# A change to a kernel

A Trainium2 kernel in raw Bass. Each change is traced through the code before it is run; then its result is given, and at the end why.

## The inputs

From the reference program:

~~~python
D_MODEL = 1024
BATCH = 1
SEQ = 1024
DEPTH = 1
CTX_LEN = 256
GRID_W = 64
HEAD_DIM = 128
N_HEADS_GDN = 4
N_HEADS_RET = 4
W_GDN = N_HEADS_GDN * HEAD_DIM
W_RET = N_HEADS_RET * HEAD_DIM
MIX_WIDTH = W_GDN + W_RET
IN_COLS = 4 * W_GDN + 4 * N_HEADS_GDN + 4 * W_RET
CONV_K = 5
CHUNK = 64
D_FF = ((8 * D_MODEL + 3 * 256 - 1) // (3 * 256)) * 256
ROPE_THETA = 10000.0
ROPE_SEQ_PAIRS = 16
ROPE_ROW_PAIRS = 24
ROPE_COL_PAIRS = 24
HALF = HEAD_DIM // 2
NORM_EPS = 1e-6
HEAD_DIM_2 = 64
ROPE_BASE = 10000.0
EPS = 1e-6
BLK = 128
A_HEADS = 8
A_KV_HEADS = 2
WINDOW = 128
SSM_HEADS = 16
SSM_HEADDIM = 64
SSM_INNER = SSM_HEADS * SSM_HEADDIM
SSM_GROUPS = 2
SSM_STATE = 128
SSM_CONV = 3
SSM_CHUNK = 128
SSM_BC = SSM_GROUPS * SSM_STATE
SSM_XBC = SSM_INNER + 2 * SSM_BC
C_HEADS = 8
C_KV_HEADS = 2
D_FF_2 = 2816
FFN_CONV = 3
A_Q_W = A_HEADS * HEAD_DIM_2
A_KV_W = A_KV_HEADS * HEAD_DIM_2
C_Q_W = C_HEADS * HEAD_DIM_2
C_KV_W = C_KV_HEADS * HEAD_DIM_2
def setup_inputs(seed=0):
    out = dict(first_inputs(seed))
    for name, value in second_inputs(seed + 1).items():
        if name != "x":
            out[name + "_2"] = value
    return out
def setup_inputs(seed=0):
    import zlib
    import numpy as np
    out = dict(_drawn_inputs(seed))
    spreads = {}
    factors = {'gdn_norm_g': 3.543,
     'ret_norm_g': 3.171,
     'ctx_2': 5.016,
     'norm1_2': 4.718,
     'norm2_2': 3.719,
     'a_sink_2': 8.0,
     'ssm_conv_b_2': 8.0,
     'ssm_D_2': 8.0,
     'ssm_norm_2': 7.468,
     'c_q_norm_2': 8.0,
     'c_k_norm_2': 8.0,
     'ffn_conv_b_2': 8.0}
    for name, (base, spread) in spreads.items():
        noise = np.random.default_rng([zlib.crc32(name.encode()), seed]).standard_normal(out[name].shape)
        drawn = base * np.exp(spread * noise) if base else spread * noise
        out[name] = jnp.asarray(drawn.astype(out[name].dtype))
    for name, factor in factors.items():
        out[name] = (out[name] * factor).astype(out[name].dtype)
    return out
~~~

## The kernel

This version passes the check below. Parts that the changes do not touch are left out, as marked.

~~~python
import numpy as np
D, CT, NL, TT = 1024, 256, 1024, 1280
NC, CX = 10, 2
DFF = 2816
NF = DFF // 128
LAT = [(0, 512), (512, 512)]
ALL = [(0, 256), (256, 512), (768, 512)]
EPS = 1e-6
QS = 128 ** -0.5
def const_tables():
    p = np.arange(128)
    i, j = p[:, None], p[None, :]
# ... lines 13 to 32 left out
    off, at = {}, 0
# ... lines 34 to 73 left out
    off, at = {}, 0
# ... lines 75 to 81 left out
def build(nc, io, out):
# ... lines 83 to 85 left out
    AF, OP = mybir.ActivationFunctionType, mybir.AluOpType
# ... lines 87 to 106 left out
        def after(self, *key):
            return self.sem, self.at.get(key, 0) if counting[0] else self.at[key]
        def now(self):
            return self.sem, self.n
# ... lines 111 to 128 left out
        def after(self, *key):
            return self.s.after(self.name, *key)
        def now(self):
            return self.s.now()
# ... lines 133 to 141 left out
        def then_inc(self, sem, by):
            return self
# ... lines 144 to 146 left out
        def wait_ge(self, sem, v):
            if counting[0] or v <= 0:
                return
            if self.met.get(sem.name, 0) < v:
                self.met[sem.name] = v
                self.q.wait_ge(sem, v)
        def matmul(self, o, l, r, start=True, stop=True):
            return Counted() if counting[0] else self.q.matmul(o, l, r, start=start, stop=stop)
# ... lines 155 to 158 left out
        def activation(self, o, i, f, **k):
            return Counted() if counting[0] else self.q.activation(o, i, f, **k)
        def ln_exp_table(self):
            if not counting[0]:
                self.q.preload_act_table_set("natural_log_exp_and_others")
# ... lines 164 to 166 left out
        def tensor_tensor(self, o, a, b, op):
            return Counted() if counting[0] else self.q.tensor_tensor(o, a, b, op)
        def tensor_scalar(self, o, a, s1, s2, *ops):
            return Counted() if counting[0] else self.q.tensor_scalar(o, a, s1, s2, *ops)
        def stt(self, o, a, s, b, op0, op1):
            return Counted() if counting[0] else self.q.scalar_tensor_tensor(o, a, s, b, op0, op1)
# ... lines 173 to 184 left out
        def dma_start(self, o, i):
            return Counted() if counting[0] else self.q.dma_start(o, i)
# ... lines 187 to 191 left out
        def take(self, *key):
            i = len(self.order)
            assert self.place.setdefault(key, i) == i, key
            self.order.append(key)
            return self.bufs[i % len(self.bufs)]
        def freed(self, *key):
            i = self.place[key] - len(self.bufs)
            if i < 0:
                return self.left_by(self.prior, self[key])
            return self.free.get(self.order[i], []) if counting[0] else self.free[self.order[i]]
# ... lines 202 to 212 left out
        def give(self, key, *evs):
            self.free[key] = list(evs)
# ... lines 215 to 228 left out
        for st in stages:
# ... lines 230 to 235 left out
    NSLOT = 2
    slots = Ring([sb(f"wslot{i}", [8 * 256]) for i in range(NSLOT)])
    slot_in = [Sem(f"w{i}", 16) for i in range(NSLOT)]
    sqr = Ring([sb(f"sq{i}", [512]) for i in range(3)])
    bank = [ctx.enter_context(nc.psum_tensor(f"bank{i}", [128, 512], f32)) for i in range(8)]
# ... lines 241 to 245 left out
    def P(n, a=0, b=None):
        o, e = poff[n]
        return par[:, o + a:(e if b is None else o + b)]
    ident, ones = C("ident"), C("ones")
    def eps(times):
        i = (1, 64, 128).index(times)
        return C("eps", i, i + 1)
    hs = [slice(x * 128, (x + 1) * 128) for x in range(4)]
# ... lines 254 to 260 left out
        for ev in slots.freed(*key):
            e.wait_ge(*ev)
        for j, (w, k0, nk, c0, wd, at) in enumerate(parts):
            src = w[k0 * 128:(k0 + nk) * 128, c0:c0 + wd].rearrange("(t p) m -> p t m", p=128)
            e.dma_start(v[:, 0:nk, at:at + wd], src).then_inc(slot_in[i](*key, j, j == len(parts) - 1), 16)
    def loaded(*key, parts=1):
        return slot_in[slots.place.get(key, 0) % NSLOT].after(*key, parts - 1, True)
# ... lines 268 to 284 left out
        def act(self, e):
            e.activation(self.scv[:, :, 0], P(self.cname), AF.Silu).then_inc(self.st.act("sc0"), 1)
            e.activation(self.scv[:, :, 1], P(self.xname), AF.Silu).then_inc(self.st.act("sc"), 1)
# ... lines 288 to 312 left out
                e.tensor_copy(self.rows[g % 2], banks[self.nm, g][0:2, 0:256]).then_inc(st.dve("row", g), 1)
# ... lines 314 to 335 left out
        def pool(self, e, n):
            for t in n:
                if t == 0:
                    self.fetch(e, 0)
                    self.fetch(e, 1)
                if t + 2 < len(self.todo):
                    self.fetch(e, t + 2)
                v = self.aw[t][:, :].rearrange("p (k m) -> p k m", m=128)
                e.wait_ge(*self.aw_in[t % 3].after(t))
                ada, _, w = self.todo[t]
                e.tensor_tensor(v, v, ada.scv[:, :, w].unsqueeze(2).to_broadcast([128, 8, 128]), OP.mult).then_inc(self.st.pool("p", t), 1)
# ... lines 347 to 360 left out
        def pe(self, e, t):
            t -= 1
            if 0 <= t < len(self.todo):
                b = self.bk.take("ada", t)
                for ev in self.bk.freed("ada", t):
                    e.wait_ge(*ev)
                e.wait_ge(*self.st.dve.after("r", t))
                e.matmul(b[:, 0:1], self.acc[t][:, :], ones[:, 0:1]).then_inc(self.st.pe("c", t), 1)
                self.acc.give((t,), self.st.pe.now())
    class Rms:
        def __init__(self, st, nm, x, nk, rngs, inv, rstd, banks, first=0, ring=sqr, adder=None):
# ... lines 372 to 379 left out
        def square(self, e, n0, n, ks=range(8)):
# ... lines 381 to 385 left out
        def root(self, e, n0, n):
            r = self.rstd[:, n0:n0 + n]
            e.wait_ge(*self.st.pe.after(self.nm, "sum", n0, self.nk - 1))
            e.activation(r, self.banks[self.nm, n0][:, 0:n], AF.Ln, scale=self.inv, bias=eps(1)).then_inc(self.st.act(self.nm, "ln", n0), 1)
            self.banks.give((self.nm, n0), self.st.act.now())
            e.wait_ge(*self.st.act.now())
            e.activation(r, r, AF.Exp, scale=-0.5).then_inc(self.st.act(self.nm, "rs", n0), 1)
# ... lines 393 to 400 left out
        def adds(self, e, ks=range(1, 8)):
            for n0, n in self.rngs:
                for k in ks:
                    sq, was = self.ring[self.nm, n0, k][:, 0:n], self.ring[self.nm, n0, k - 1][:, 0:n]
                    e.wait_ge(*self.st.act.after(self.nm, "sq", n0, k))
                    e.wait_ge(*(self.adder.after(self.nm, "sq", n0, k - 1) if k > 1 else self.st.act.after(self.nm, "sq", n0, 0)))
                    e.tensor_tensor(sq, sq, was, OP.add).then_inc(self.adder(self.nm, "sq", n0, k), 1)
# ... lines 408 to 423 left out
        def dve(self, e, i):
            st, gs, (n0, n), w = self.st, self.gs, self.rngs[i], self.which[i]
            e.wait_ge(*st.dve.after(self.nm, "gs", w))
            for k in range(0, 8, 2):
                a = self.h(k, n0, n)
                e.wait_ge(*self.units[n0, k].after(self.nm, "u", n0, k))
                e.tensor_scalar(a, a, gs[:, w * 8 + k:w * 8 + k + 1], self.shift(k, w), OP.mult, OP.add).then_inc(st.dve(self.nm, "h", n0, k), 1)
        def act(self, e, i):
            (n0, n), w = self.rngs[i], self.which[i]
            e.wait_ge(*self.st.dve.after(self.nm, "gs", w))
            for k in range(1, 8, 2):
                a = self.h(k, n0, n)
                e.wait_ge(*self.units[n0, k].after(self.nm, "u", n0, k))
                e.activation(a, a, AF.Identity, scale=self.gs[:, w * 8 + k:w * 8 + k + 1], bias=self.shift(k, w)).then_inc(self.st.act(self.nm, "h", n0, k), 1)
# ... lines 438 to 462 left out
        def act(e):
            e.ln_exp_table()
            e.wait_ge(*d.after(nm, "abs"))
            e.activation(ex, ex, AF.Exp, scale=-1.0).then_inc(a(nm, "exp"), 1)
            e.wait_ge(*d.after(nm, "u"))
            e.activation(q, u, AF.Ln).then_inc(a(nm, "ln"), 1)
# ... lines 469 to 484 left out
    row = sb("row", [512])
# ... lines 486 to 498 left out
        n0, n = ALL[i]
# ... lines 500 to 566 left out
        for n0, n in ALL:
# ... lines 568 to 633 left out
        for ev in bk_p.freed("kk", c):
# ... lines 635 to 710 left out
            e.tensor_tensor(R2[:, :, j + 1:16, 0:w], R2[:, :, j + 1:16, 0:w], t, OP.add).then_inc(d("row", B, j), 1)
# ... lines 712 to 795 left out
        at = (6 + CT if m < 4 else 2 if n0 == 0 else 6) + n0
# ... lines 797 to 800 left out
        for n0, n in ALL:
# ... lines 802 to 851 left out
                product(e, b[:, 0:n], [(wtile(s, k, m % 2 * 128), h1(k, n0, n)) for k in range(8)]).then_inc(gp.pe("mm", m, n0), 1)
# ... lines 853 to 882 left out
        for n0, n in ALL:
# ... lines 884 to 1090 left out
        for ev in gp.ends() + [hs_out.after("out"), ks_out.after("out")]:
# ... lines 1092 to 1109 left out
    def gs_pe(e):
# ... lines 1111 to 1145 left out
        def ks(s):
# ... lines 1147 to 1299 left out
                e.tensor_copy(o[:, :], b[:, :]).then_inc(gs.dve("S", s, d), 1)
# ... lines 1301 to 1401 left out
    class Gate:
        def __init__(self, nm, col, h, y, gname, there, ready):
            self.st, self.nm, self.col, self.h, self.y, self.gname, self.there, self.ready = Stage(nm), nm, col, h, y, gname, there, ready
            self.sq = sb("sq" + nm, [4 * NL])
# ... lines 1406 to 1413 left out
        def act(self, e):
# ... lines 1415 to 1420 left out
            def root(x):
                rst = self.rsts.take("r", x)
                for ev in self.rsts.freed("r", x):
                    e.wait_ge(*ev)
                e.ln_exp_table()
                for n0, n in LAT:
                    e.wait_ge(*st.pe.after("norm", x, n0))
                    e.activation(rst[:, n0:n0 + n], self.bk["norm", x, n0][:, 0:n], AF.Ln, scale=1.0 / 128, bias=eps(1)).then_inc(st.act("ln", x, n0), 1)
                    self.bk.give(("norm", x, n0), st.act.now())
                for n0, n in LAT:
                    e.wait_ge(*st.act.after("ln", x, n0))
                    e.activation(rst[:, n0:n0 + n], rst[:, n0:n0 + n], AF.Exp, scale=-0.5).then_inc(st.act("rs", x, n0), 1)
# ... lines 1433 to 1461 left out
                    product(e, b[:, 0:n], [(wtile(s, k, m % 2 * 128), self.h(k, CT + n0, n)) for k in range(8)]).then_inc(st.pe("mm", m, n0), 1)
# ... lines 1463 to 1498 left out
    gg1.bk, gg1.tiles = bk_r, at1
# ... lines 1500 to 1516 left out
        for i, (n0, n) in enumerate([ALL[1], ALL[2], ALL[0]]):
# ... lines 1518 to 1576 left out
            product(e, b[:, 0:n], [(wtile(s, k, m % 2 * 128), hb(k, n0, n)) for k in range(8)]).then_inc(rp.pe("mm", *t), 1)
# ... lines 1578 to 1670 left out
            e.tensor_tensor(rp_dst(*t), rtmp[t[:3]][:, 0:n], tn[:, 0:n], OP.add).then_inc(rp.dve("sum", *t), 1)
# ... lines 1672 to 1695 left out
    rs = Stage("rs", rp)
# ... lines 1697 to 1758 left out
                e.tensor_copy(nxt[:, :], b[:, :]).then_inc(rs.dve("S", c, d), 1)
# ... lines 1760 to 1816 left out
    def rg_pe(e):
        barrier(e, rs)
        for x in range(4):
            for n0, n in LAT:
# ... lines 1821 to 1823 left out
                e.matmul(b[:, 0:n], ones, yl[:, gg2.at(x, n0, n)]).then_inc(rg.pe("mean", x, n0), 1)
        gg2.pe(e)
    def rg_dve(e):
        barrier(e, rs)
        for x in range(4):
            for n0, n in LAT:
                a = gg2.at(x, n0, n)
                e.wait_ge(*rg.pe.after("mean", x, n0))
                e.stt(yr[:, a], bk_g["mean", x, n0][:, 0:n], -1.0 / 128, yl[:, a], OP.mult, OP.add).then_inc(rg.dve("c", x, n0), 1)
# ... lines 1833 to 1839 left out
        for i, (n0, n) in enumerate(ALL[1:]):
# ... lines 1841 to 1844 left out
    class Split:
        def __init__(self, nm, n=2):
            self.ring = Ring([(sb(f"{nm}h{i}", [1024], f32r), sb(f"{nm}l{i}", [1024], f32r)) for i in range(n)])
        def parts(self, key, nk):
            return [t[:, 0:nk * 128].rearrange("p (t m) -> p t m", m=128) for t in self.ring[key]]
        def act(self, e, st, key, wkey, nk, m, nparts, before=()):
            self.ring.take(*key)
            for ev in self.ring.freed(*key):
                e.wait_ge(*ev)
            for ev in before:
                e.wait_ge(*ev)
            src = slots[wkey][:, :].rearrange("p (t m) -> p t m", m=256)[:, 0:nk, m:m + 128]
            e.wait_ge(*loaded(*wkey, parts=nparts))
            e.activation(self.parts(key, nk)[0], src, AF.Copy).then_inc(st.act("cut", *key), 1)
        def dve(self, e, st, key, wkey, nk, m, last):
            src = slots[wkey][:, :].rearrange("p (t m) -> p t m", m=256)[:, 0:nk, m:m + 128]
            hv, lv = self.parts(key, nk)
            e.wait_ge(*st.act.after("cut", *key))
# ... lines 1863 to 1870 stand in the diff
            ws = slice(k * 128, (k + 1) * 128)
            xh, xl = xs(k)
            e.matmul(o, wh[:, ws], xh, start=k == 0, stop=False)
            e.matmul(o, wh[:, ws], xl, start=False, stop=False)
            i = e.matmul(o, wl[:, ws], xh, start=False, stop=k == nk - 1)
        return i
# ... lines 1877 to 1881 left out
    def spread_row(e, rc, n0, n, b):
        for c in range(n // 128):
            i = e.matmul(b[:, hs[c]], rc[:, n0 // 128 + c:n0 // 128 + c + 1].to_broadcast([128, 128]), ident)
        return i
    class SumSq:
        def __init__(self, nm, x, rc, there):
            self.st, self.x, self.rc, self.there = Stage(nm, sums[0].st if sums else None), x, rc, there
            sums.append(self)
        def act(self, e, k, n0, n):
            sq = sqr.take(self, n0, k)
            for ev in sqr.freed(self, n0, k):
                e.wait_ge(*ev)
# ... lines 1894 to 1921 stand in the diff
            return self.st.pe.after("row", n0)
    class SumSq2(SumSq):
        def pe_tile(self, e, k, n0, n):
            if k == 0 and n0 == 0:
                e.wait_ge(*fn.dve.after("g2"))
                e.matmul(bank[6][:, 0:16], ident, C("offF", 112, 128), start=True, stop=False).then_inc(self.st.pe("zero"), 1)
            e.wait_ge(*self.st.act.after("sq", n0, k))
            for c in range(4):
                at = (n0 // 128 + c) * 2
                i = e.matmul(bank[6][:, at:at + 2], sqr[self, n0, k][:, hs[c]], gf2[:, k * 2:k * 2 + 2], start=False, stop=k == 7 and at == 14)
            i.then_inc(self.st.pe("sum", n0, k), 1)
            sqr.give((self, n0, k), self.st.pe.now())
    class OutProj:
        def __init__(self, nm, w, y, x, gate, sp2):
            self.st, self.nm, self.w, self.y, self.x, self.gate = Stage(nm), nm, w, y, x, gate
# ... lines 1937 to 1947 left out
        def act(self, e):
            for k in range(8):
                for n0, n in LAT:
                    e.activation(self.yh[:, k * NL + n0:k * NL + n0 + n], self.y(k, n0, n), AF.Copy).then_inc(self.st.act("y", k, n0), 1)
                if k == 0:
                    self.cut_act(e, 0)
            for j in range(8):
                if j < 7:
                    self.cut_act(e, j + 1)
                for n0, n in LAT:
                    self.sp2.act(e, j, n0, n)
            self.sp2.act_root(e)
        def dve(self, e, x_ready, prep=lambda e, j: None):
            for k in range(8):
                for n0, n in LAT:
                    a = slice(k * NL + n0, k * NL + n0 + n)
                    e.wait_ge(*self.st.act.after("y", k, n0))
                    e.tensor_tensor(self.yl[:, a], self.y(k, n0, n), self.yh[:, a].bitcast(f32), OP.subtract).then_inc(self.st.dve("y", k, n0), 1)
# ... lines 1966 to 1977 left out
        def pe(self, e):
            todo = [(j, n0, n) for j in range(8) for n0, n in LAT]
            for i, (j, n0, n) in enumerate(todo):
                b = self.bk.take("mm", self.nm, j, n0)
                for ev in self.bk.freed("mm", self.nm, j, n0):
                    e.wait_ge(*ev)
                e.wait_ge(*self.st.dve.after("cut", self.nm, j))
                wh, wl = self.split.ring[self.nm, j]
                product3(e, b[:, 0:n], wh, wl, lambda k: self.xs(k, n0, n), 8,
                         lambda k: [self.st.dve.after("y", k, n0)]).then_inc(self.st.pe("mm", j, n0), 1)
                if n0:
                    self.split.ring.give((self.nm, j), self.st.pe.now())
            self.sp2.pe(e)
        def pool(self, e):
            for j in range(8):
                for n0, n in LAT:
                    self.sp2.pool(e, j, n0, n)
    x1 = sb("x1", [8 * NL])
# ... lines 1996 to 2005 left out
    def op1_sp(e):
        op1.sp(e, (0, 1))
        barrier(e, gg2.st)
        e.dma_start(x1[:, :].rearrange("p (k t) -> p k t", t=NL), io["xT"]).then_inc(x1_in("in"), 16)
# ... lines 2010 to 2021 left out
    FP = 4
    class Ffn:
        def __init__(self, nm, split, ups, down, x, gate, mv, gname, ss_in, conv):
# ... lines 2025 to 2039 left out
            self.ada, self.tiles = None, []
            for f0 in range(0, NF, FP):
                nf = min(FP, NF - f0)
                self.tiles += [("u", f, w) for f in range(f0, f0 + nf) for w in range(2)]
                self.tiles += [("d", f0, m) for m in range(8)]
        def wkey(self, t):
            kind, f, m = t
            return (self.nm, kind, f) if kind == "u" else (self.nm, kind, f, m // 2)
        def sp(self, e):
            for t in self.tiles:
                kind, f, m = t
                if kind == "u" and m == 0:
                    load(e, self.wkey(t), [(self.ups[0][0], 0, 8, self.ups[0][1] + f * 128, 128, 0), (self.ups[1][0], 0, 8, self.ups[1][1] + f * 128, 128, 128)])
                elif kind == "d" and m % 2 == 0:
# ... lines 2054 to 2063 stand in the diff
            for n0, n in LAT:
                for k in range(8):
                    e.wait_ge(*self.st.dve.after("t", k, n0))
                    e.activation(self.hi[:, k * NL + n0:k * NL + n0 + n], self.tr[k, n0][:, 0:n], AF.Identity, bias=self.shift(k)).then_inc(self.st.act("h", k, n0), 1)
        def norm_dve(self, e):
            d = self.st.dve
            e.stt(gs1[:, 0:8], self.mv[:, 32:40, 0], 1.0, P(self.gname), OP.add, OP.mult).then_inc(d("gs"), 1)
            def low(k, n0, n):
                a = slice(k * NL + n0, k * NL + n0 + n)
                e.wait_ge(*self.st.act.after("h", k, n0))
                e.stt(self.lo[:, a], self.tr[k, n0][:, 0:n], self.shift(k), self.hi[:, a].bitcast(f32), OP.add, OP.subtract).then_inc(d("l", k, n0), 1)
                self.tr.give((k, n0), d.now())
            for n0, n in LAT:
                e.wait_ge(*d.after("gs"))
                e.wait_ge(*self.ss_in.rs(n0))
                for k in range(8):
# ... lines 2080 to 2082 left out
                    e.stt(tmp[:, 0:n], self.x(k, n0, n), gs1[:, k:k + 1], self.ss_in.row(n0)[:, 0:n], OP.mult, OP.mult).then_inc(d("t", k, n0), 1)
                    if k:
                        low(k - 1, n0, n)
                low(7, n0, n)
# ... lines 2087 to 2092 stand in the diff
                    b = self.bk.take(t, n0)
                    for ev in self.bk.freed(t, n0):
                        e.wait_ge(*ev)
                    e.wait_ge(*st.dve.after("cut", *t))
                    wh, wl = self.split.ring[t]
                    if kind == "u":
                        product3(e, b[:, 0:n], wh, wl, lambda k: self.hs(k, n0, n), nk, lambda k: [st.dve.after("l", k, n0)]).then_inc(st.pe("mm", t, n0), 1)
                    else:
                        product3(e, b[:, 0:n], wh, wl, lambda k: self.as_(k, n0, n), nk, lambda k: [st.pool.after("a", f + k, n0)]).then_inc(st.pe("mm", t, n0), 1)
                self.split.ring.give(t, st.pe.now())
                if self.ada:
                    self.ada.pe(e, self.tiles.index(t))
                if kind == "d" and f + FP >= NF and m >= 2 and not self.conv:
# ... lines 2106 to 2112 stand in the diff
        def act(self, e):
            st = self.st
            pf, pb = (poff["ffn_conv_w_2"][0], poff["ffn_conv_b_2"][0]) if self.conv else (0, 0)
            def keep(f, n0, n, src):
                a = slice(f % FP * NL + n0, f % FP * NL + n0 + n)
                if f >= FP:
                    e.wait_ge(*st.pe.after("mm", ("d", f // FP * FP - FP, 7), 512))
                e.wait_ge(*st.dve.after("up", f, n0))
                e.activation(self.ah[:, a], src, AF.Copy).then_inc(st.act("a", f, n0), 1)
            for i, t in enumerate(self.tiles):
# ... lines 2123 to 2129 stand in the diff
                        continue
                    b = self.bk[t, n0]
                    if m:
                        keep(f, n0, n, self.gacc[f,][:, n0:n0 + n] if self.conv else self.szr[f, n0][:, 0:n])
                    elif self.conv:
# ... lines 2135 to 2143 left out
                        if n0:
# ... lines 2145 to 2148 left out
                            e.activation(acc[:, :], raw[:, 0:NL], AF.Identity, scale=par[:, pf + f:pf + f + 1], bias=par[:, pb + f:pb + f + 1]).then_inc(st.act("tap", f), 1)
                            e.wait_ge(*st.dve.after("tap", f, 2))
                            e.activation(acc[:, :], acc[:, :], AF.Silu).then_inc(st.act("silu", f), 1)
                    else:
                        sz = self.szr.take(f, n0)
                        for ev in self.szr.freed(f, n0):
                            e.wait_ge(*ev)
# ... lines 2156 to 2166 stand in the diff
                kind, f, m = t
                if i + 1 < len(self.tiles):
                    self.cut_dve(e, self.tiles[i + 1])
                if self.ada:
                    self.ada.dve(e, i)
                if kind == "u" and m == 0:
                    if self.conv:
                        raw, acc = self.graw[f,], self.gacc[f,]
                        e.wait_ge(*st.act.after("tap", f))
                        for j in (1, 2):
                            e.stt(acc[:, :], raw[:, j:j + NL], par[:, pf + j * 22 + f:pf + j * 22 + f + 1], acc[:, :], OP.mult, OP.add).then_inc(st.dve("tap", f, j), 1)
# ... lines 2178 to 2184 stand in the diff
                        e.wait_ge(*st.act.after("silu", *((f,) if self.conv else (f, n0))))
                        e.wait_ge(*st.pe.after("mm", t, n0))
                        e.tensor_tensor(a, a, b[:, 0:n], OP.mult).then_inc(st.dve("up", f, n0), 1)
                    else:
                        a = self.x(m, n0, n)
                        e.wait_ge(*st.pe.after("mm", t, n0))
                        if f:
                            e.wait_ge(*st.dve.after("x", f - FP, m, n0))
                        elif self.ada:
# ... lines 2194 to 2199 stand in the diff
                for i in range(2):
                    e.memset(self.graw.bufs[i][:, :], 0.0).then_inc(st.pool("pad", i), 1)
            if self.ada:
                e.wait_ge(*st.dve.after("l", 7, 512))
                self.ada.pool(e, [0])
            for i, (kind, f, m) in enumerate(self.tiles):
                for n0, n in LAT if kind == "u" and m else ():
                    a = slice(f % FP * NL + n0, f % FP * NL + n0 + n)
                    src = self.gacc[f,][:, n0:n0 + n] if self.conv else self.szr[f, n0][:, 0:n]
                    e.wait_ge(*st.act.after("a", f, n0))
                    e.tensor_tensor(self.al[:, a], src, self.ah[:, a].bitcast(f32), OP.subtract).then_inc(st.pool("a", f, n0), 1)
                    if not self.conv:
                        self.szr.give((f, n0), st.pool.now())
                if self.conv and kind == "u" and m:
# ... lines 2214 to 2226 stand in the diff
    ffn1 = Ffn("ffn1", sp_f, [(io["w_ffn_in"], 0), (io["w_ffn_in"], DFF)], io["w_ffn_out"], X1, lambda m: ad1.mv[:, 40 + m, 0:1],
               ad1.mv, "norm_ffn_g", op1.sp2, False)
    ad2 = Ada("ad2", io["w_mod_2"], "b_mod_2", "c_2", "c_ctx_2", mod2, sc2, None, [], None)
# ... lines 2230 to 2233 left out
    def ffn1_act(e):
        barrier(e, op1.st, op1.sp2.st)
        ad2.act(e)
        ffn1.cut_act(e, ffn1.tiles[0])
# ... lines 2238 to 2267 left out
    def fn_g2(e):
        g2 = gf2[:, :].rearrange("p (k w) -> p k w", w=2)
        e.tensor_copy(g2[:, :, 0], ones[:, 0:8]).then_inc(fn.dve("g1"), 1)
        e.tensor_tensor(g2[:, :, 1], P("final_g"), P("final_g"), OP.mult).then_inc(fn.dve("g2"), 1)
# ... lines 2272 to 2274 left out
        S = bank[6][:, 0:16].rearrange("p (c w) -> p c w", w=2)
# ... lines 2276 to 2285 left out
        for n0, n in LAT:
# ... lines 2287 to 2292 left out
    def fn_act(e):
# ... lines 2294 to 2296 left out
        def root(r, s, key):
            e.activation(r, s, AF.Ln, scale=1.0 / D, bias=eps(1)).then_inc(a("ln", key), 1)
            e.wait_ge(*a.now())
            e.activation(r, r, AF.Exp, scale=-0.5).then_inc(a(key), 1)
# ... lines 2301 to 2303 left out
        def squares(ks):
            for k in ks:
                sq = sqr.take("cx", k)
# ... lines 2307 to 2315 left out
        for n0, n in ALL[1:] + ALL[:1]:
# ... lines 2317 to 2340 left out
    xs, BT, Bt, CTm = rb("xs", [NC * 512]), rb("BT", [TT]), rb("Bt", [NC * 128]), rb("CTm", [NL])
    def c32(t):
        return t[:, :].rearrange("p (c x) -> p c x", x=32)
    class SsmProj:
# ... lines 2345 to 2433 left out
                    product(e, b[:, 0:n], [(wtile(s, k, j % 2 * 128), hv2(k, n0, n)) for k in range(8)]).then_inc(st.pe("mm", f, n0), 1)
# ... lines 2435 to 2444 left out
        def act(self, e):
# ... lines 2446 to 2459 left out
            for j, f in enumerate(self.tiles):
# ... lines 2461 to 2484 left out
                bias = par[:, self.cb + f:self.cb + f + 1]
# ... lines 2486 to 2542 left out
        def pool(self, e):
            st = self.st
            barrier(e, *self.before)
            e.wait_ge(*xs_out.after(7))
            for i in range(2):
                e.memset(self.raws.bufs[i][:, :], 0.0).then_inc(st.pool("pad", i), 1)
            f = 8 + self.g
            acc = self.accs["acc", f]
            e.wait_ge(*st.act.after("silu", f))
            e.tensor_copy(BT[:, 0:256], acc[:, 0:256]).then_inc(st.pool("BT", 0), 1)
            e.tensor_copy(BT[:, 256:TT], acc[:, 258:1282]).then_inc(st.pool("BT", 1), 1)
    r64 = "p (x n) -> p x n"
    class SsmScan:
# ... lines 2556 to 2586 left out
        def parts(self, st, c):
# ... lines 2588 to 2638 left out
        def pe(self, e):
# ... lines 2640 to 2666 left out
            def inside(i):
# ... lines 2668 to 2674 left out
                for h in range(8):
                    for m in (i - 1, i):
                        last = e.matmul(b[:, h * 64:(h + 1) * 64], self.Mx[m][:, h * 128:(h + 1) * 128],
# ... lines 2678 to 2799 left out
        def pool(self, e):
# ... lines 2801 to 2829 left out
                    e.tensor_tensor(self.yc(c), self.yc(c), self.ys[s, d][:, :], OP.add).then_inc(st.pool("add", s, d), 1)
                    self.ys.give((s, d), st.pool.now())
            def step(i):
                if i < 18:
                    s, d = self.todo[i]
                    if s:
                        c = order[d][s]
                        col = self.col(c, d)
                        hv = self.H[d][:, :].rearrange(r64, n=64)
# ... lines 2839 to 2895 left out
        for i, (m, n0, n) in enumerate(ZB):
# ... lines 2897 to 2904 left out
        for kind, m in tiles:
# ... lines 2906 to 2917 left out
        kind, m = ZT[t]
        sp_z.act(e, sz, (kind, m), (kind + "0", m // 2), 8, m % 2 * 128, 1)
    def cut_dve(e, t):
        kind, m = ZT[t]
        sp_z.dve(e, sz, (kind, m), (kind + "0", m // 2), 8, m % 2 * 128, m % 2 and t > 1)
    def sz_pe(e):
        barrier(e, sc_[1].st)
        for t, (kind, m) in enumerate(ZT):
            for n0, n in LAT:
# ... lines 2927 to 2935 left out
                wh, wl = sp_z.ring[kind, m]
# ... lines 2937 to 2954 left out
        for n0, n in LAT:
# ... lines 2956 to 2965 left out
        for t, (kind, m) in enumerate(ZT[0:8]):
# ... lines 2967 to 2997 left out
        for i, (m, n0, n) in enumerate(OB):
# ... lines 2999 to 3007 left out
        for n0, n in LAT:
# ... lines 3009 to 3013 left out
        for i, (m, n0, n) in enumerate(ZB):
# ... lines 3015 to 3038 left out
        for i, (m, n0, n) in enumerate(OB):
# ... lines 3040 to 3051 left out
    class Merge:
# ... lines 3053 to 3094 left out
        def pe(self, e):
            st, bk = self.st, self.bk
            barrier(e, *self.before)
            for m, n0, n in self.blocks:
# ... lines 3099 to 3105 left out
                else:
                    e.wait_ge(*st.dve.after("cut", self.nm, m))
                    wh, wl = self.split.ring[self.nm, m]
# ... lines 3109 to 3176 left out
    class AttGroup:
        def __init__(self, at, g, before):
# ... lines 3179 to 3212 left out
            tiles, later = self.tiles(), range(self.early + 1, 8)
# ... lines 3214 to 3226 left out
        def gate(self, b):
            return self.g * 4 + b // 2, b % 2 * 512
        def gate_early_pe(self, e, b):
# ... lines 3230 to 3236 left out
            wh, wl = sp_z.ring[self.nm, "g", m]
# ... lines 3238 to 3284 left out
        def cut_act(self, e, kind, m, of=None):
            self = of or self
            key, wkey, at = self.cut_of(kind, m)
            sp_z.act(e, self.cut_stage(kind, m), key, wkey, 8, at, 2 if kind == "k" else 1)
        def cut_dve(self, e, kind, m, of=None):
            self = of or self
            key, wkey, at = self.cut_of(kind, m)
# ... lines 3292 to 3315 left out
        def lags(self, j):
            ln, lr = (None, j - 1) if self.win else (j - 1, j - 2)
# ... lines 3318 to 3320 left out
        def item_pe(self, e, t):
# ... lines 3322 to 3327 left out
            wh, wl = sp_z.ring[self.nm, kind, m]
# ... lines 3329 to 3335 left out
        def operands(self, e):
            last = self.items[-1]
# ... lines 3338 to 3363 left out
        def proj_act(self, e):
# ... lines 3365 to 3368 left out
            for j in range(len(self.items) + 3):
# ... lines 3370 to 3395 left out
                if tr:
                    kind, m, n0, n = tr
                    src = self.fqs[tr] if self.turns(tr) else self.raws[tr]
# ... lines 3399 to 3407 left out
        def proj_dve(self, e):
            st, bk = self.sj, self.bk
            for j in range(len(self.items) + 3):
# ... lines 3411 to 3414 left out
                if tr:
                    kind, m, n0, n = tr
                    l0 = n0 - CT
                    src = self.raws[tr]
                    if self.turns(tr):
                        src = self.fqs.take(*tr)
# ... lines 3421 to 3475 left out
        def tiles(self):
# ... lines 3477 to 3483 left out
        def pe(self, e):
            st = self.st
            def maxima(n, i):
                xs, ks, kn, _ = self.maxima(n)[i]
# ... lines 3488 to 3500 left out
            def scores(n, j, c):
# ... lines 3502 to 3512 left out
                last = j == len(self.chunks(n)) - 1
                if last and not self.win:
                    self.Q2.give((n,), st.pe.now())
            def av(n, j, c):
                last = j == len(self.chunks(n)) - 1
# ... lines 3518 to 3567 left out
        def dve(self, e):
            st, d = self.st, self.st.dve
            def maxima(n, i):
                xs, ks, kn, at = self.maxima(n)[i]
# ... lines 3572 to 3631 left out
            def put(n):
                b, r = self.bo[n,], self.rr[n,]
                e.wait_ge(*d.after("r", n))
                for x in range(2):
                    o = self.at.y[x * 64:x * 64 + 64, self.g * 2 * NL:(self.g * 2 + 2) * NL].rearrange("p (m n) -> p m n", n=NL)[:, :, n * 128:(n + 1) * 128]
                    v, w = (a[0:64, :].rearrange("p (m x n) -> p m x n", x=2, n=128)[:, :, x, :] for a in (b, r))
                    e.tensor_tensor(o, v, w, OP.mult).then_inc(d("y", n, x), 1)
                self.bo.give((n,), d.now())
                self.rr.give((n,), d.now())
# ... lines 3641 to 3733 left out
    class Attention:
# ... lines 3735 to 3779 left out
        def v_tokens(self, e):
            bk = self.groups[0].bk
            for c0, nn in ((0, 2), (2, 4), (6, 4)):
                e.wait_ge(*self.sv.pe.after("vt", c0))
                for g in range(2):
                    e.wait_ge(*self.st.pool.after("one", g))
                    src = bk["vt", c0][:, 0:nn * 128].rearrange("p (c x) -> p c x", x=128)[:, :, g * 64:g * 64 + 64]
# ... lines 3787 to 3789 left out
        def v_low(self, e):
            bk = self.groups[0].bk
            for c0, nn in ((0, 2), (2, 4), (6, 4)):
                e.wait_ge(*self.sv.act.after("v", c0, 1))
                for g in range(2):
                    src = bk["vt", c0][:, 0:nn * 128].rearrange("p (c x) -> p c x", x=128)[:, :, g * 64:g * 64 + 64]
# ... lines 3796 to 3808 left out
        def pe(self, e):
            if self.win:
                e.wait_ge(*sz.dve.after("hc"))
            e.wait_ge(*self.sv.dve.after("cut", "v", self.br))
            wh, wl = sp_z.ring["v", self.br]
            for n0, n in ALL:
                b = self.bk.take("v", n0)
                for ev in self.bk.freed("v", n0):
                    e.wait_ge(*ev)
                product3(e, b[:, 0:n], wh, wl, h_halves(n0, n), 8).then_inc(self.st.pe("v", n0), 1)
            sp_z.ring.give(("v", self.br), self.st.pe.now())
            for gr in self.groups:
                gr.proj_pe(e)
                gr.operands(e)
                gr.pe(e)
# ... lines 3824 to 3897 left out
    def X2r(k, n0, n):
        return x2[:, k * NL + n0:k * NL + n0 + n]
# ... lines 3900 to 3905 left out
    ffn2 = Ffn("ffn2", sp_f2, [(io["ffn_w_gate_2"], 0), (io["ffn_w_up_2"], 0)], io["ffn_w_down_2"], X2r, lambda m: ad2.mv[:, 40 + m, 0:1],
               ad2.mv, "norm2_2", op2.sp2, True)
    ln = Stage("ln")
    def op2_pool(e):
        barrier(e, mg2.st)
        e.wait_ge(*xs_out.after(7))
        e.dma_start(x2[:, :], io["xspill"]).then_inc(x2_in("in"), 16)
# ... lines 3913 to 3916 left out
    def op2_dve(e):
        barrier(e, mg2.st)
        def norm(e, j):
            for n0, n in LAT:
                a = X2r(j, n0, n)
                e.wait_ge(*ln.pe.after("row", n0))
                e.stt(a, a, P("final_g", j, j + 1), bank[7 - n0 // 512][:, 0:n], OP.mult, OP.mult).then_inc(ln.dve("x1", j, n0), 1)
            e.wait_ge(*ln.dve.now())
        op2.dve(e, lambda: x2_in.after("in"), norm)
    def op2_pe(e):
        barrier(e, mg2.st)
        for n0, n in LAT:
            spread_row(e, rn1, n0, n, bank[7 - n0 // 512]).then_inc(ln.pe("row", n0), 1)
        op2.pe(e)
    def ffn2_act(e):
        barrier(e, op2.st, op2.sp2.st)
        ffn2.cut_act(e, ffn2.tiles[0])
        ffn2.norm_act(e)
        ffn2.act(e)
    def ffn2_dve(e):
# ... lines 3937 to 3955 stand in the diff
                e.wait_ge(*ln.dve.after("x", k, n0))
                e.dma_start(out[:, k, n0:n0 + n], X2r(k, n0, n)).then_inc(out_sem("x", k, n0), 16)
        e.wait_ge(*out_sem.after("x", 7, 512))
# ... lines 3959 to 4008 left out
    def dve(e):
# ... lines 4010 to 4023 left out
        att1.dve(e)
        mg1.dve(e)
        att2.dve(e)
# ... lines 4027 to 4033 stand in the diff
        gs_pool(e)
        gate1_pool(e)
        rp_pool(e)
# ... lines 4037 to 4112 left out
def kernel(**inputs):
# ... lines 4114 to 4118 left out
    io = {n: nc.dram_tensor("in_" + n, v.shape, _mybir.dt.from_np(v.dtype), kind="ExternalInput").ap() for n, v in arrays.items()}
    io["xspill"] = nc.dram_tensor("xspill", (128, 8 * NL), _mybir.dt.float32, kind="Internal").ap()
    for n in ("kspill", "vspill"):
        io[n] = nc.dram_tensor(n, (TT, 512), _mybir.dt.float32, kind="Internal").ap()
    io["kks"] = nc.dram_tensor("kks", (TT, 512), _mybir.dt.float32, kind="Internal").ap()
    io["gcT"] = nc.dram_tensor("gcT", (80, 128), _mybir.dt.float32, kind="Internal").ap()
    io["acsT"] = nc.dram_tensor("acsT", (320, 128), _mybir.dt.float32, kind="Internal").ap()
    io["gspill"] = nc.dram_tensor("gspill", (128, 8 * NL), _mybir.dt.float32, kind="Internal").ap()
    io["hspill"] = nc.dram_tensor("hspill", (128, 8 * TT), _mybir.dt.float32, kind="Internal").ap()
    io["mspill"] = nc.dram_tensor("mspill", (128, 8 * NL), _mybir.dt.float32, kind="Internal").ap()
    io["zspill"] = nc.dram_tensor("zspill", (128, 8 * NL), _mybir.dt.float32, kind="Internal").ap()
# ... lines 4130 to 4134 left out
~~~

## The check

Each version is built for the chip and then run in the instruction-level simulator with its race detector on. The run must end, and the outputs must be finite and agree with the reference within bounds. A version can fail by a data race, a semaphore race, a deadlock, NaN or inf, wrong values, a read of memory that it has not written, or a refusal by the build. The simulator fills memory that was never written with NaN and refuses most reads of bytes that still belong to an earlier tile.

## Change 1, to the kernel above

~~~diff
--- before.py
+++ after.py
@@ -1863,8 +1863,11 @@
             e.tensor_tensor(lv, src, hv.bitcast(f32), OP.subtract).then_inc(st.dve("cut", *key), 1)
             if last:
                 slots.give(wkey, st.dve.now())
-    def product3(e, o, wh, wl, xs, nk, before=None):
+    def product3(e, o, wh, wl, xs, nk, before=None, between=()):
         for k in range(nk):
+            for at, put in between:
+                if at == k:
+                    put()
             if before:
                 for ev in before(k):
                     e.wait_ge(*ev)
@@ -1894,28 +1897,42 @@
             e.wait_ge(*self.there(k, n0))
             e.activation(sq[:, 0:n], self.x(k, n0, n), AF.Square).then_inc(self.st.act("sq", n0, k), 1)
         def pool(self, e, k, n0, n):
-            if k:
+            if 0 < k < 7:
                 sq, was = sqr[self, n0, k][:, 0:n], sqr[self, n0, k - 1][:, 0:n]
                 e.wait_ge(*self.st.act.after("sq", n0, k))
                 e.wait_ge(*(self.st.pool.after("sq", n0, k - 1) if k > 1 else self.st.act.after("sq", n0, 0)))
                 e.tensor_tensor(sq, sq, was, OP.add).then_inc(self.st.pool("sq", n0, k), 1)
                 sqr.give((self, n0, k - 1), self.st.pool.now())
+        def pe_sum(self, e, n0):
+            if n0:
+                e.wait_ge(*self.st.act.after("ln", 0))
+            e.wait_ge(*self.st.pool.after("sq", n0, 6))
+            e.wait_ge(*self.st.act.after("sq", n0, 7))
+            for c in range(4):
+                o = bank[6][:, n0 // 128 + c:n0 // 128 + c + 1]
+                e.matmul(o, sqr[self, n0, 6][:, hs[c]], ones[:, 0:1], start=True, stop=False)
+                i = e.matmul(o, sqr[self, n0, 7][:, hs[c]], ones[:, 0:1], start=False, stop=True)
+            i.then_inc(self.st.pe("sum", n0), 1)
+            for k in (6, 7):
+                sqr.give((self, n0, k), self.st.pe.now())
+        def pe_row(self, e, n0):
+            e.wait_ge(*self.st.act.after("rs", n0))
+            spread_row(e, self.rc, n0, 512, self.row(n0)).then_inc(self.st.pe("row", n0), 1)
         def pe(self, e):
             for n0, n in LAT:
-                e.wait_ge(*self.st.pool.after("sq", n0, 7))
-                for c in range(4):
-                    i = e.matmul(bank[6][:, n0 // 128 + c:n0 // 128 + c + 1], sqr[self, n0, 7][:, hs[c]], ones[:, 0:1])
-                i.then_inc(self.st.pe("sum", n0), 1)
-                sqr.give((self, n0, 7), self.st.pe.now())
-            e.wait_ge(*self.st.act.after("rs"))
+                self.pe_sum(e, n0)
             for n0, n in LAT:
-                spread_row(e, self.rc, n0, n, self.row(n0)).then_inc(self.st.pe("row", n0), 1)
+                self.pe_row(e, n0)
+        def root(self, e, n0):
+            a = self.rc[:, n0 // 128:n0 // 128 + 4]
+            e.wait_ge(*self.st.pe.after("sum", n0))
+            e.activation(a, bank[6][:, n0 // 128:n0 // 128 + 4], AF.Ln, scale=1.0 / D, bias=eps(1)).then_inc(self.st.act("ln", n0), 1)
+            e.wait_ge(*self.st.act.now())
+            e.activation(a, a, AF.Exp, scale=-0.5).then_inc(self.st.act("rs", n0), 1)
         def act_root(self, e):
             e.ln_exp_table()
-            e.wait_ge(*self.st.pe.after("sum", 512))
-            e.activation(self.rc[:, :], bank[6][:, 0:8], AF.Ln, scale=1.0 / D, bias=eps(1)).then_inc(self.st.act("ln"), 1)
-            e.wait_ge(*self.st.act.now())
-            e.activation(self.rc[:, :], self.rc[:, :], AF.Exp, scale=-0.5).then_inc(self.st.act("rs"), 1)
+            for n0, n in LAT:
+                self.root(e, n0)
         def row(self, n0):
             return bank[7 - n0 // 512]
         def rs(self, n0):
@@ -2054,10 +2071,81 @@
                     load(e, self.wkey(t), [(self.down, f, min(FP, NF - f), m * 128, 256, 0)])
         def nk(self, t):
             return 8 if t[0] == "u" else min(FP, NF - t[1])
+        def last(self, t):
+            return self.conv and t[0] == "d" and t[1] + FP >= NF
+        def quad(self, m):
+            nk = NF - self.tiles[-1][1]
+            at = slice(m % 4 * nk * 128, (m % 4 + 1) * nk * 128)
+            return [b[:, at] for b in self.split.ring["quad", m // 4]]
         def cut_act(self, e, t):
-            self.split.act(e, self.st, t, self.wkey(t), self.nk(t), t[2] % 2 * 128, 2 if t[0] == "u" else 1)
+            if not self.last(t):
+                self.split.act(e, self.st, t, self.wkey(t), self.nk(t), t[2] % 2 * 128, 2 if t[0] == "u" else 1)
+            elif t[2] % 4 == 0:
+                self.split.ring.take("quad", t[2] // 4)
+                for ev in self.split.ring.freed("quad", t[2] // 4):
+                    e.wait_ge(*ev)
+                for m in range(t[2], t[2] + 4):
+                    k = ("d", t[1], m)
+                    src = slots[self.wkey(k)][:, :].rearrange("p (t m) -> p t m", m=256)[:, 0:self.nk(k), m % 2 * 128:m % 2 * 128 + 128]
+                    e.wait_ge(*loaded(*self.wkey(k), parts=1))
+                    e.activation(self.quad(m)[0].rearrange("p (t m) -> p t m", m=128), src, AF.Copy).then_inc(self.st.act("cut", *k), 1)
         def cut_dve(self, e, t):
-            self.split.dve(e, self.st, t, self.wkey(t), self.nk(t), t[2] % 2 * 128, t[2] % 2)
+            if not self.last(t):
+                self.split.dve(e, self.st, t, self.wkey(t), self.nk(t), t[2] % 2 * 128, t[2] % 2)
+            elif t[2] % 4 == 0:
+                for m in range(t[2], t[2] + 4):
+                    k = ("d", t[1], m)
+                    src = slots[self.wkey(k)][:, :].rearrange("p (t m) -> p t m", m=256)[:, 0:self.nk(k), m % 2 * 128:m % 2 * 128 + 128]
+                    hv, lv = (b.rearrange("p (t m) -> p t m", m=128) for b in self.quad(m))
+                    e.wait_ge(*self.st.act.after("cut", *k))
+                    e.tensor_tensor(lv, src, hv.bitcast(f32), OP.subtract).then_inc(self.st.dve("cut", *k), 1)
+                    if m % 2:
+                        slots.give(self.wkey(k), self.st.dve.now())
+        def last_pe(self, e):
+            st, f, ss = self.st, self.tiles[-1][1], self.ss
+            for n0, n in LAT:
+                for m in range(8):
+                    t = ("d", f, m)
+                    b = self.bk.take(t, n0)
+                    for ev in self.bk.freed(t, n0):
+                        e.wait_ge(*ev)
+                    e.wait_ge(*st.dve.after("cut", *t))
+                    wh, wl = self.quad(m)
+                    product3(e, b[:, 0:n], wh, wl, lambda k: self.as_(k, n0, n), NF - f, lambda k: [st.pool.after("a", f + k, n0)]).then_inc(st.pe("mm", t, n0), 1)
+                    if n0 and m == 2:
+                        ss.pe_sum(e, 0)
+                    if n0 and m == 5:
+                        ss.pe_row(e, 0)
+            ss.pe_sum(e, 512)
+            ss.pe_row(e, 512)
+        def last_act(self, e):
+            for n0, n in LAT:
+                for m in range(8):
+                    self.ss.act(e, m, n0, n)
+                    if n0 and m == 2:
+                        self.ss.root(e, 0)
+                    if m == 7 and not n0:
+                        e.ln_exp_table()
+            self.ss.root(e, 512)
+        def last_dve(self, e, scale):
+            st, f = self.st, self.tiles[-1][1]
+            done = 0
+            for n0, n in LAT:
+                for m in range(8):
+                    t, a = ("d", f, m), self.x(m, n0, n)
+                    b = self.bk[t, n0]
+                    e.wait_ge(*st.pe.after("mm", t, n0))
+                    e.wait_ge(*st.dve.after("x", f - FP, m, n0))
+                    e.stt(a, b[:, 0:n], self.gate(m), a, OP.mult, OP.add).then_inc(st.dve("x", f, m, n0), 1)
+                    self.bk.give((t, n0), st.dve.now())
+                    if n0 and m == 6:
+                        scale(e, 0, n, range(2))
+            scale(e, 0, 512, range(2, 8))
+            scale(e, 512, 512, range(8))
+        def last_pool(self, e):
+            for n0, n in LAT:
+                for m in range(8):
+                    self.ss.pool(e, m, n0, n)
         def shift(self, k):
             return self.mv[:, 24 + k, 0:1]
         def norm_act(self, e):
@@ -2087,6 +2175,8 @@
         def pe(self, e):
             st = self.st
             for t in self.tiles:
+                if self.last(t):
+                    continue
                 kind, f, m = t
                 nk = self.nk(t)
                 for n0, n in LAT:
@@ -2106,7 +2196,7 @@
                     for n0, n in LAT:
                         self.ss.pe_tile(e, m - 2, n0, n)
             if self.conv:
-                self.ss.pe(e)
+                self.last_pe(e)
             for m in () if self.conv else (6, 7):
                 for n0, n in LAT:
                     self.ss.pe_tile(e, m, n0, n)
@@ -2123,7 +2213,7 @@
                 kind, f, m = t
                 if i + 1 < len(self.tiles):
                     self.cut_act(e, self.tiles[i + 1])
-                for n0, n in LAT:
+                for n0, n in () if self.last(t) else LAT:
                     if kind == "d":
                         if f + FP >= NF and m:
                             self.ss.act(e, m - 1, n0, n)
@@ -2156,11 +2246,11 @@
                         e.wait_ge(*st.pe.after("mm", t, n0))
                         e.activation(sz[:, 0:n], b[:, 0:n], AF.Silu).then_inc(st.act("silu", f, n0), 1)
                         self.bk.give((t, n0), st.act.now())
-            for n0, n in LAT:
+            if self.conv:
+                self.last_act(e)
+            for n0, n in () if self.conv else LAT:
                 self.ss.act(e, 7, n0, n)
-            if self.conv:
-                self.ss.act_root(e)
-        def dve(self, e):
+        def dve(self, e, scale=None):
             st = self.st
             pf = poff["ffn_conv_w_2"][0] if self.conv else 0
             for i, t in enumerate(self.tiles):
@@ -2178,7 +2268,7 @@
                             e.wait_ge(*st.dve.now())
                         self.graw.give((f,), st.dve.now())
                     continue
-                for n0, n in LAT:
+                for n0, n in () if self.last(t) else LAT:
                     b = self.bk[t, n0]
                     if kind == "u":
                         a = self.gacc[f,][:, n0:n0 + n] if self.conv else self.szr[f, n0][:, 0:n]
@@ -2194,6 +2284,8 @@
                             e.wait_ge(*self.ada.st.dve.after("mod", m))
                         e.stt(a, b[:, 0:n], self.gate(m), a, OP.mult, OP.add).then_inc(st.dve("x", f, m, n0), 1)
                     self.bk.give((t, n0), st.dve.now())
+            if self.conv:
+                self.last_dve(e, scale)
         def pool(self, e):
             st = self.st
             if self.conv:
@@ -2214,13 +2306,11 @@
                     self.gacc.give((f,), st.pool.now())
                 if self.ada and i + 1 < len(self.ada.todo):
                     self.ada.pool(e, [i + 1])
-                if kind == "d" and f + FP >= NF:
-                    if self.conv:
-                        for n0, n in LAT:
-                            self.ss.pool(e, m, n0, n)
-                    elif m % 2:
-                        e.wait_ge(*st.dve.after("x", f, m, 512))
-                        e.dma_start(io["xspill"][:, (m - 1) * NL:(m + 1) * NL], x1[:, (m - 1) * NL:(m + 1) * NL]).then_inc(xs_out(m), 16)
+                if kind == "d" and f + FP >= NF and not self.conv and m % 2:
+                    e.wait_ge(*st.dve.after("x", f, m, 512))
+                    e.dma_start(io["xspill"][:, (m - 1) * NL:(m + 1) * NL], x1[:, (m - 1) * NL:(m + 1) * NL]).then_inc(xs_out(m), 16)
+            if self.conv:
+                self.last_pool(e)
     fn = Stage("fn")
     cx_in, xs_out = Sem("cx", 16), Sem("xspill", 16)
     sp_f = Split("wf")
@@ -3937,19 +4027,19 @@
         barrier(e, op2.st, op2.sp2.st)
         ffn2.cut_dve(e, ffn2.tiles[0])
         ffn2.norm_dve(e)
-        ffn2.dve(e)
+        ffn2.dve(e, scale_dve)
     def ffn2_pe(e):
         barrier(e, op2.st, op2.sp2.st)
         ffn2.pe(e)
     def ffn2_pool(e):
         barrier(e, op2.st, op2.sp2.st)
         ffn2.pool(e)
-    def last_dve(e):
-        for n0, n in LAT:
-            e.wait_ge(*ffn2.ss.rs(n0))
-            for k in range(8):
-                a = X2r(k, n0, n)
-                e.stt(a, a, P("final_norm_2", k, k + 1), ffn2.ss.row(n0)[:, 0:n], OP.mult, OP.mult).then_inc(ln.dve("x", k, n0), 1)
+    def scale_dve(e, n0, n, ks):
+        e.wait_ge(*ffn2.ss.rs(n0))
+        for k in ks:
+            a = X2r(k, n0, n)
+            e.wait_ge(*ffn2.ss.st.act.after("sq", n0, k))
+            e.stt(a, a, P("final_norm_2", k, k + 1), ffn2.ss.row(n0)[:, 0:n], OP.mult, OP.mult).then_inc(ln.dve("x", k, n0), 1)
     def last_sp(e):
         for n0, n in LAT:
             for k in range(8):
@@ -4027,7 +4117,6 @@
         mg2.dve(e)
         op2_dve(e)
         ffn2_dve(e)
-        last_dve(e)
     def pool(e):
         a_pool(e)
         gp_pool(e)
~~~

### Trace

1. Hunks in order.
- `product3`: unused `between=()`.
- `SumSq.pool`: adds only for 0 < k < 7. New `pe_sum`, `pe_row`, `root` per n0. They touch `bank[6]` columns 0..7, `bank[7]`/`bank[6]` through `row(n0)`, `rc`, ring `sqr` (3 slots) and keys "sum", "ln", "rs", "row". Both `op1.sp2`/`op2.sp2` and `ffn2.ss` are affected.
- `Ffn.last`, `quad`, `cut_act`, `cut_dve`: the last down group of ffn2 is cut four tiles to one `split.ring` slot, keys ("quad",0), ("quad",1); `slots` (2).
- `last_pe`, `last_act`, `last_dve`, `last_pool`: n0 outer, m inner; `self.bk`, `x2`, `sqr`.
- `Ffn.pe/act/dve/pool`: skip last tiles, call the `last_*` methods.
- `scale_dve` replaces `last_dve`, with a new wait on act "sq".

2. Shapes. NF = 22, FP = 4, so groups start at 0,4,...,20. The last has f = 20, nk = 2. `quad(m)` slices m%4*256 to (m%4+1)*256, up to 1024, the width of the Split buffers. `product3` slices 0:128 and 128:256 of it. All fit, with the same f32r dtype as `parts`.

3. Split ring (default n=2; the definition of `sp_f2` is left out). Take order: ..., u(21,0), u(21,1), quad0, quad1. quad0 waits for u(21,0)'s give, quad1 for u(21,1)'s, both made in `Ffn.pe` before `last_pe`. Act cuts quad0 at i = u(21,1), before `keep(21)`. It needs loads d(20,0), d(20,1), which need slots u20 and u21. DVE frees u21 in `cut_dve(u(21,1))`, which needs only act's cut of it, earlier on act. quad1 at i = d3 needs loads d(20,2), d(20,3), freed by DVE's quad0 cut at m = 1, 3. That cut comes before "up" 21 on DVE and waits only on act cuts. This chain has no cycle.

4. `sqr` in OutProj. Take order is (0,0),(512,0),(0,1),(512,1),..., index 2k + n0/512 counted from OutProj's first take, and takes three apart share a slot. Take i waits for the give of i-3.
- (0,6) is index 12, (512,6) 13, (0,7) 14, (512,7) 15.
- Index 14 waits on 11 = (512,5), given by pool's add (512,6).
- Index 15 waits on 12 = (0,6), now given in `pe_sum(0)`. That needs pool (0,6) and act (0,7), both before index 15. PE reaches it after all OutProj matmuls, whose cuts act made earlier.
No cycle here, and `freed` orders the overwrite of the slot of (0,6) after the PE read.

5. `bank[6]` in `SumSq.pe`. Does PE write the bank while ACT reads it? The Trainium skill, PSUM — Partial Sum Buffer, states that two engines on one bank and quadrant collide even on disjoint columns.
- `pe_sum(512)` waits `act.after("ln", 0)`, so the read of columns 0:4 is finished.
- `root(512)` waits "sum" 512.
- `pe_row(0)` writes `bank[7]`.
- `pe_row(512)` writes `bank[6]` after "rs" 512, which follows "ln" 512 through `wait_ge(*self.st.act.now())`.
"ln" 0 needs only "sum" 0, and act's (512,7) square before it needs the same, so the added wait is satisfiable.

6. Accumulation in `pe_sum`. Each column c is a start=True matmul followed at once by a start=False one. The next start clears bits, not data, and that column's group is already closed. Column sum = running sum of k 0..6 plus square 7, which is the old total. Output is [128,1] fp32 in PSUM, legal for PE.

7. `sqr` in ffn2's new order. Index j = m for n0=0, j = 8+m for n0=512.
- (0,3) waits (0,0), given by pool add 1. (0,7) waits (0,4), given by add 5. (512,0) waits (0,5), given by add 6.
- (512,1) waits (0,6) and (512,2) waits (0,7). Both are given in `pe_sum(0)`, which PE issues after mm(512,2).
- (512,7) waits (512,4). (512,6) and (512,7) are given in `pe_sum(512)`.
The first three takes wait on op2.sp2's last three: (512,6), (0,7), (512,7), all given in `pe_sum`.

8. Does the delayed give close a cycle? mm(512,0..2) needs bank gives from DVE, whose `stt` waits only on PE "mm" and DVE's earlier "x". `pe_sum(0)` needs act (0,7) and pool (0,6), which precede (512,1). Act then does (512,1), (512,2), `root(0)`. PE does mm 3,4,5, then `pe_row(0)` waiting "rs" 0. Act's (512,2) needs DVE x(512,2), already possible. DVE after m = 6 calls `scale(0, range(2))`, which waits "row" 0, issued before mm(512,6). mm(512,7) needs a bank that DVE gave at m ≤ 6, given before that scale. `pe_sum(512)` needs act (512,7), hence DVE x(512,7), which follows the two scales. Every wait is met.

9. Banks in ffn2's tail. `scale(0)` reads `bank[7]`, written only by `pe_row(0)`, while PE writes `bank[6]` and the `bk` ring. The banks of `self.bk` are left out. The `norm_dve` reads of `ss_in.row` (banks 7 and 6) precede DVE's "x" increments. `pe_sum(0)` waits act sq (0,7), which waits `there`, so the writes follow those reads. `scale(512)` reads `bank[6]` after "row" 512, PE's last write.

10. `x2` hazards. `scale_dve` overwrites X2r(k,n0) after `act.after("sq", n0, k)`, so ACT's read is finished. That square waited on `there(k, n0)`, whose definition is left out; it is the gate for reading the final x, which gives DVE's read-after-write its semaphore. `last_dve` keeps the wait on ("x", 16, m, n0). `rc`: `root(512)` writes columns 4:8 while `pe_row(0)` reads 0:4, disjoint SBUF bytes. Each read follows its own "rs".

11. Counters and removed blocks. "rs" and "ln" gain n0; the printed users are updated. Pool key ("sq", n0, 7) vanishes and its only printed waiter is replaced. SumSq2 is used through `act` and `pe_tile`, with no pool call on ffn1's path. `last_sp` waits ln.dve ("x",k,n0), incremented in the order n0=0 k 0..7, then 512, as before. The skipped `split.ring.give` for last tiles has no later printed taker. The table load now sits between squares; the Trainium skill, ScalarE: Activation LUTs, lists square among its functions and says cheap ones fill every set, and OutProj's `act_root` loads it before both roots.

12. Weighing. No step reached a fault. The tightest spot is the three-slot `sqr` ring, resolved in steps 4 and 8. The riskiest new access is PE's write of `bank[6]` columns 4..7 near ACT's read of columns 0..3, closed by `e.wait_ge(*self.st.act.after("ln", 0))`. The residual risk lies in unprinted users of the changed keys. The version should pass.

Verdict before the run: it passes the check (chance of passing: 82 in 100).

### Result

The version passed the check. It also gave the right result on a Trainium2 chip.

## Why change 1 passed

A near version failed with a data race:

~~~text
PsumBankConflict: PSUM bank conflict (core 0): PE WRITE(bank6) and the earlier Activation READ(bank6) both use PSUM bank 6, partitions 0-31, and nothing orders them: the earlier instruction is Activation instruction #895 and engine PE is only synchronized with Activation instructions through #894.
Prior Instruction I-2414 : ACT Activation out=[dt.float32@rcs0_set:[[8, 128], [1, 4]]] in=[dt.float32@bank6_set:[[512, 128], [1, 4]], dt.float32@cst_set+256:[[1798, 128], [1, 1]], 0.0009765625, 0] func=ActivationFunctionType.Ln  update:S[s_op1_ss_act]++1
[cut]
~~~

From that version to this one:

~~~diff
--- before.py
+++ after.py
@@ -1905,4 +1905,6 @@
                 sqr.give((self, n0, k - 1), self.st.pool.now())
         def pe_sum(self, e, n0):
+            if n0:
+                e.wait_ge(*self.st.act.after("ln", 0))
             e.wait_ge(*self.st.pool.after("sq", n0, 6))
             e.wait_ge(*self.st.act.after("sq", n0, 7))
~~~

The tightest place is `bank[6]` in the OutProj path. Before the change, one `Ln` read `bank[6][:, 0:8]` after "sum" 512, so every PE write of the sums was finished. Now `root(e, 0)` reads columns 0..3 having waited on PE only for "sum" 0, while `SumSq.pe` goes straight on to `pe_sum(e, 512)`, which writes columns 4..7.

The deciding rule comes from the Trainium skill, PSUM — Partial Sum Buffer: two engines on one bank and quadrant collide even on disjoint columns, and colliding reads return wrong data. `e.wait_ge(*self.st.act.after("ln", 0))` holds PE until that read completes.

The near version lacks this wait. Its message agrees with the page and names the reader: an `Ln` of `[1, 4]` columns from `bank6` into `rcs0`, scale 0.0009765625 = 1/1024, updating `s_op1_ss_act`. That is op1's `root`, instruction #895. The message is cut before it names the writer. The code gives `pe_sum(e, 512)`: the only other later write of `bank[6]` in `SumSq.pe`, `pe_row(e, 512)`, waits on "rs" 512, which comes after that `Ln`. The added wait stands in front of the matmuls of `pe_sum(e, 512)`. Without it, the last ACT wait there, `act.after("sq", n0, 7)`, names a square issued before both roots, which fits "only synchronized ... through #894".

In ffn2's tail, `pe_row(e, 0)` waits on "rs" 0 before `pe_sum(e, 512)`, so PE is already ordered there. The near version on a chip: not run.

The trace in hindsight. Step 5 decided it: it named PE's write of `bank[6]` against ACT's read and closed it with the "ln" 0 wait, the line the near version lacks.

Several steps rested on left-out lines: step 3 (`sp_f2` and its ring size), step 7 (no other `sqr` take between op2.sp2 and ffn2), step 9 (the banks of `self.bk`, and `there`) and step 10 (`there`). Step 11 inferred that `Square` is in the loaded set; the page names relu, copy, identity and abs as fillers. The pass settles the doubts on the rings and on unprinted users of the changed keys, and the chip run gave the right result with that table order.

To carry over. When one evacuation of a PSUM bank is split into per-range reads so that the first starts early, check that the next matmul into that bank waits for the read's completion, even where the columns are disjoint. Check every caller of the split method, since one caller may be ordered by another wait and the next may not.
